# A change to a kernel

A Trainium2 kernel in Tile. Each change is traced through the code before it is run; then its result is given, and at the end why.

## The inputs

From the reference program:

~~~python
D_MODEL = 1024
BATCH = 1
SEQ = 1024
DEPTH = 1
DEC_BATCH = 1
DEC_SEQ = 64
PAST_LEN = 512
CHUNK = 64
N_HEADS_A = 16
N_KV_A = 4
HEAD_DIM_A = 64
GROUP_A = N_HEADS_A // N_KV_A
WINDOW = 128
WINDOW_CHUNKS = WINDOW // CHUNK
BAND = (WINDOW_CHUNKS + 1) * CHUNK
ROT_DIM = HEAD_DIM_A // 4
ROPE_THETA = 500000.0
WIDTH_A = N_HEADS_A * HEAD_DIM_A
KV_WIDTH_A = N_KV_A * HEAD_DIM_A
N_HEADS_B = 8
HEAD_DK_B = 128
HEAD_DV_B = 128
CONV_W = 4
QK_WIDTH_B = N_HEADS_B * HEAD_DK_B
WIDTH_B = N_HEADS_B * HEAD_DV_B
CONV_CH = 2 * QK_WIDTH_B + WIDTH_B
SPLITS = (WIDTH_A, KV_WIDTH_A, KV_WIDTH_A, WIDTH_A, CONV_CH, N_HEADS_B, N_HEADS_B, WIDTH_B, D_MODEL, D_MODEL)
D_IN = sum(SPLITS)
ALPHA = (2.0 * DEPTH) ** 0.25
BETA_INIT = (8.0 * DEPTH) ** -0.25
LN_EPS = 1e-5
RMS_EPS = 1e-6
L2_EPS = 1e-6
NEG_INF = -1e30
kernel_name = "hybrid_swa_sink_gated_deltanet_stream_step"
_first_inputs = setup_inputs
_narrow_inputs = setup_inputs
~~~

The reference program's inputs, by name, type and shape:

~~~text
x_prompt: float32 [1, 1024, 1024]
x_sample: float32 [1, 64, 1024]
cache_attn_k: float32 [1, 128, 4, 64]
cache_attn_v: float32 [1, 128, 4, 64]
state_conv: float32 [1, 3, 3072]
state_delta: float32 [1, 8, 128, 128]
w_in: float32 [1024, 8720]
attn_sinks: float32 [16]
conv_w: float32 [4, 3072]
a_log: float32 [8]
dt_bias: float32 [8]
delta_norm_w: float32 [128]
w_o_attn: float32 [1024, 1024]
w_o_delta: float32 [1024, 1024]
w_out: float32 [1024, 1024]
ln_g: float32 [1024]
ln_b: float32 [1024]
~~~

## The kernel

This version passes the check below. Parts that the changes do not touch are left out, as marked.

~~~python
import itertools
from contextlib import ExitStack, contextmanager, nullcontext
import numpy as np
import concourse.bacc as bacc
import concourse.bass as bass
import concourse.tile as tile
from concourse import mybir
from concourse.bass_utils import run_bass_kernel_spmd
F32 = mybir.dt.float32
F32R = mybir.dt.float32r
I32 = mybir.dt.int32
U8 = mybir.dt.uint8
AF = mybir.ActivationFunctionType
ALU = mybir.AluOpType
AX = mybir.AxisListType
PSUM = bass.MemoryType.PSUM
DRAM = bass.MemoryType.DRAM
D = 1024
SEQ = 1024
DEC = 64
NT = SEQ + DEC
KT = 8
PAST = 512
CH = 64
NCH = SEQ // CH + 1
NPAIR = 4
ALPHA = 2.0 ** 0.25
LN_EPS = 1e-5
RMS_EPS = 1e-6
L2_EPS = 1e-6
GROUPS = ((0, 384), (384, 384), (768, 320))
PBW = 8 * NT
EARLY, LATE, LATER = (0, 1, 2, 3, 4, 5, 6, 7), (2, 3, 4, 5, 6, 7, 0, 1), (4, 5, 6, 7, 0, 1, 2, 3)
KW = SEQ + 128 + DEC
HN = NT // 4
QUARTERS = tuple((i * HN, HN) for i in range(4))
SWAPMASK = [i + 8 if i % 16 < 8 else i - 8 for i in range(32)]
KSWAPMASK = [i + 8 if i < 8 else i - 8 if i < 16 else i for i in range(32)]
HS = (slice(0, 64), slice(64, 128))
SHORT = 2310
BLOCKS = (70000, 76000, 52000, 79000)
NORM = 11984
STEP = (2200, 2100, 1450)
PROD = 3672
UNIT = 8797
EDGE = False
READY = (4, 6)
GATES = (0, 1, 1, 0)
CGROUPS = ((0, 4), (4, 4), (8, 4), (12, 4), (16, 1))
class Build:
    def __init__(self, nc, tc, I, O):
        self.nc, self.tc, self.I, self.O = nc, tc, I, O
        self.n = 0
        self.order = EARLY
        self.hp = 0
        self.wn = 0
    def nm(self, s):
        self.n += 1
        return f"{s}_{self.n}"
    @contextmanager
    def urgent(self):
        tc = self.tc
        p = tc.cur_priority
        tc.cur_priority = self.hp
        yield
        self.hp = tc.cur_priority
        tc.cur_priority = p
    def t(self, pool, shape, tag, dt=F32, bufs=None):
        kw = {} if bufs is None else {"bufs": bufs}
        return pool.tile(shape, dt, tag=tag, name=self.nm(tag), **kw)
    def ps(self, shape=(128, 512)):
        return self.bgp.tile([128, 512], F32, tag="bg", name=self.nm("bg"), bufs=5)
    def pjt(self):
        return self.pjp.tile([128, 512], F32, tag="pj", name=self.nm("pj"), bufs=3)
    def split(self, hi, lo, raw, pin=False):
        i = self.nc.scalar.activation(hi, raw, AF.Copy)
        if pin:
            self.tc.keep_in_program_order(i)
        self.nc.vector.tensor_tensor(lo, raw, hi.bitcast(F32), ALU.subtract)
    def rsqrt(self, out, a, tag, w):
        nc = self.nc
        ti = self.t(self.tiny, [128, w], tag + "i", I32)
        tf = self.t(self.tiny, [128, w], tag + "f")
        m = out.shape[0]
        ti, tf = ti[:m], tf[:m]
        nc.vector.tensor_scalar(ti, a.bitcast(I32), 1, None, ALU.logical_shift_right)
        nc.vector.tensor_scalar(out.bitcast(I32), ti, -1.0, float(0x5F3759DF), ALU.mult, ALU.add)
        for _ in range(3):
            nc.vector.tensor_tensor(tf, out, out, ALU.mult)
            nc.vector.scalar_tensor_tensor(tf, tf, -0.5, a, ALU.mult, ALU.mult)
            nc.vector.scalar_tensor_tensor(out, tf, 1.5, out, ALU.add, ALU.mult)
    def mm(self, o, l, r, start=True, stop=True, skip=False):
        self.tc.keep_in_program_order(self.nc.tensor.matmul(o, l, r, start=start, stop=stop, skip_group_check=skip))
    def tr(self, o, x):
        self.tc.keep_in_program_order(self.nc.tensor.transpose(o, x, self.ident))
    def weave(self, chain, fill, scale=1.0):
        tc = self.tc
        need = 0
        base = tc.cur_priority
        lead, rest = base, base + 400_000
        for want in chain:
            lead = tc.cur_priority
            tc.cur_priority = rest
            need += want * scale
            while need > 0:
                n = next(fill, None)
                if n is None:
                    need = 0
                else:
                    need -= n
            rest = tc.cur_priority
            tc.cur_priority = lead
        tc.cur_priority = rest
    @staticmethod
    def drain(work):
        for _ in work:
            pass
    def weights(self, parts=1, also=None):
        nc = self.nc
        with self.urgent():
            raw = self.t(self.wp, [128, KT, 128], "wraw", bufs=2)
            hi = self.t(self.wp, [128, KT, 128], "whi", F32R, bufs=2)
            lo = self.t(self.wp, [128, KT, 128], "wlo", F32R, bufs=2)
            for i in range(parts):
                k = slice(i * KT // parts, (i + 1) * KT // parts)
                nc.sync.dma_start(raw[:, k], self.I["w_tiles"][self.wn][:, k])
                if also:
                    also(i)
            for i in range(parts):
                k = slice(i * KT // parts, (i + 1) * KT // parts)
                self.split(hi[:, k], lo[:, k], raw[:, k])
            self.wn += 1
        return hi, lo
    def mm3(self, ps, hi, lo, kt, a, n, first, last):
        xk = self.ring[kt]
        self.mm(ps, hi[:, kt, :], xk[:, 0, a : a + n], first, False)
        yield n
        self.mm(ps, hi[:, kt, :], xk[:, 1, a : a + n], False, False)
        yield n
        self.mm(ps, lo[:, kt, :], xk[:, 0, a : a + n], False, last)
        yield n
    def project(self, evac, edge=False, w=None, soon=False):
        hi, lo = w or self.weights()
        pss = [None] * 3
        if edge:
            for g, (a, n) in enumerate(GROUPS):
                pss[g] = self.ps() if bool(w) == EDGE else self.pjt()
            for i, kt in enumerate(self.order):
                for g, (a, n) in enumerate(GROUPS):
                    yield from self.mm3(pss[g][:, :n], hi, lo, kt, a, n, i == 0, i == KT - 1)
            with self.urgent():
                for g, (a, n) in enumerate(GROUPS):
                    evac(g, a, n, pss[g][:, :n])
        else:
            for g, (a, n) in enumerate(GROUPS):
                ps = self.pjt()
                for kt in range(KT):
                    yield from self.mm3(ps[:, :n], hi, lo, kt, a, n, kt == 0, kt == KT - 1)
                with self.urgent() if soon else nullcontext():
                    evac(g, a, n, ps[:, :n])
    def load_x(self):
        nc = self.nc
        raw = self.raw = [self.t(self.rp2, [128, NT], "ring2", bufs=12) for _ in range(KT)]
        self.ring = [self.t(self.rp, [128, 2, NT], "ring", F32R) for _ in range(KT)]
        self.w0 = []
        def load(k, a, n, q):
            q.dma_start(raw[k][:, a : a + n], self.I["xT"][k, :, a : a + n])
        with self.urgent():
            act = self.t(self.vb, [128, 8], "act")
            nc.gpsimd.memset(act[:, 0:1], 0.0)
            nc.scalar.activation(act[:, 0:1], act[:, 0:1], AF.Copy)
        for g, (a, n) in enumerate(GROUPS):
            def also(i):
                for k in (2 * i, 2 * i + 1):
                    load(k, a, n, nc.sync)
            if g < 2:
                self.w0.append(self.weights(4 if g == 0 else 2, also if g == 0 else None))
            with self.urgent():
                if g > 0:
                    for k in range(KT):
# ... lines 181 to 184 left out
    def fetch(self, src, raw, order=range(KT)):
        for kt in order:
            self.nc.sync.dma_start(raw[kt], src[kt])
    def refill(self, raw, src, order):
        self.order = order
        self.fetch(src, raw, [k for k in order if k < len(raw)])
        w = self.weights()
        raw = list(raw)
        while len(raw) < KT:
            raw.append(self.t(self.wp, [128, NT], "wraw", bufs=2))
            with self.urgent():
                self.fetch(src, raw, (len(raw) - 1,))
        self.reload(raw)
        return w
    def reload(self, raw):
        new = []
        for kt in self.order:
            with self.urgent():
                xk = self.t(self.rp, [128, 2, NT], "ring", F32R)
                self.split(xk[:, 0, :], xk[:, 1, :], raw[kt])
            new.append(xk)
        self.ring = [new[self.order.index(kt)] for kt in range(KT)]
    def consts(self):
        nc, I = self.nc, self.I
        cf = self.t(self.cp, [128, 2 * 128 + 2 * 64], "cf")
        nc.sync.dma_start(cf, I["cf"])
        c = lambda i: cf[:, i * 128 : (i + 1) * 128]
        self.ident, self.stru2 = c(0), c(1)
        self.later = self.t(self.cp, [128, 128], "later", F32R)
        nc.scalar.activation(self.later, self.stru2, AF.Copy)
        c = lambda i: cf[:, 256 + i * 64 : 256 + (i + 1) * 64]
        self.cmask, self.id64 = (c(i) for i in range(2))
        self.masks = self.t(self.cp, [128, 2, 32], "masks", U8)
        mf = self.t(self.vb, [128, 384], "rsh", bufs=2)[:, :64].rearrange("p (a b) -> p a b", a=2)
        nc.sync.dma_start(mf, I["masks"])
        nc.vector.tensor_copy(self.masks, mf)
        sm = self.t(self.cp, [128, 24 * 4 + 24 * 3 + 4 + 4 + 1 + 8 + 12], "sm")
        nc.sync.dma_start(sm, I["small"])
        self.convw = sm[:, 0:96].rearrange("p (t j) -> p t j", j=4)
        self.sconv = sm[:, 96:168].rearrange("p (t j) -> p t j", j=3)
        self.alog, self.dtb, self.dnw = sm[:, 168:172], sm[:, 172:176], sm[:, 176:177]
        self.sink = sm[:, 177:185].rearrange("p (g u) -> p g u", u=2)
        self.m4, self.m16, self.m32, self.m64 = sm[:, 185:189], sm[:, 189:191], sm[:, 191:195], sm[:, 195:197]
        self.nsink = self.t(self.cp, [128, 4, 2], "nsink")
        nc.vector.tensor_scalar(self.nsink, self.sink, -1.0, None, ALU.mult)
        self.ncv = self.t(self.cp, [128, 24, 2, 3], "ncv")
        self.cg = []
        for i in range(2):
            c = self.t(self.ws, [128, HN], "u", bufs=6)[:, :256]
            nc.sync.dma_start(c, I["cg"][:, i * 256 : i * 256 + 256])
            self.cg += [c[:, :128], c[:, 128:]]
    def sums_x(self):
        self.T = {}
        late, parts = [], []
        sub = lambda d, x, y: self.nc.gpsimd.tensor_tensor(d, x, y, ALU.subtract)
        for k in range(4):
            (b11, b12), (b21, b22) = (
                [x.rearrange("p (g h n) -> p h g n", g=2, h=2)[:, h] for h in range(2)] for x in (self.raw[k], self.raw[4 + k]))
            t3 = self.t(self.vb, [128, 2, HN], "t3")
            t4 = self.t(self.vb, [128, 2, HN], "t4", bufs=4)
            sub(t3, b22, b12)
            sub(b11, b12, b11)
            sub(b22, b22, b11)
            sub(t4, b21, b22)
            late.append(t4)
            yield
            for i, x in ((2, b22), (1, b11), (3, t3)):
                d = self.T[i, k] = self.t(self.rp2, [128, 2, 2, HN], "ring2", F32R, bufs=12)
                self.split(d[:, 0], d[:, 1], x, True)
            yield
        with self.urgent():
            self.place_last(late)
    def place_last(self, src):
        for k in range(4):
            d = self.ring[k].rearrange("p s (g h n) -> p s h g n", g=2, h=2)[:, :, 1]
            self.split(d[:, 0], d[:, 1], src[k])
    def restore_x(self):
        raws = []
        for j in range(2):
            raw = self.t(self.wp, [128, 2, 2, HN], "wraw", bufs=2)
            for k in range(2):
                src = self.I["xT"][2 * j + k].rearrange("p (g h n) -> p h g n", g=2, h=2)[:, 1]
                self.nc.sync.dma_start(raw[:, k], src)
            raws += [raw[:, 0], raw[:, 1]]
        with self.urgent():
            self.place_last(raws)
    def operand(self, name, k, g):
        if name[0] == "T" and name != "T4":
            d = self.T[int(name[1]), k]
            return d[:, 0, g], d[:, 1, g]
        kt, h = {"B11": (k, 0), "T4": (k, 1), "B21": (4 + k, 0), "B22": (4 + k, 1)}[name]
        c = slice((2 * g + h) * HN, (2 * g + h + 1) * HN)
        return self.ring[kt][:, 0, c], self.ring[kt][:, 1, c]
    def weights7(self):
        nc = self.nc
        out = []
        with self.urgent():
            raw = []
            for m in range(2):
                r = self.t(self.wp, [128, KT, 128], "wraw", bufs=2)
                nc.sync.dma_start(r, self.I["w_tiles"][self.wn + m])
                raw.append(r)
            self.wn += 2
            a11, a12, a21, a22 = (raw[m][:, 4 * k : 4 * k + 4] for m in range(2) for k in range(2))
            S = self.t(self.ws, [128, 2, 4, 128], "sums")
            s1, s2, s3, s4 = S[:, 0], S[:, 1], a21, a12
            sub = lambda d, x, y, op: nc.gpsimd.tensor_tensor(d, x, y, op)
            sub(s1, a21, a22, ALU.add)
            sub(s2, s1, a11, ALU.subtract)
            sub(s3, a11, a21, ALU.subtract)
            for i, x in enumerate((a11, a12, s2, s1, s3, a22, s4)):
                if i == 2:
                    sub(s4, a12, s2, ALU.subtract)
                pool, tag, bufs = ((self.wp, "whi", 2), (self.wp, "wlo", 2), (self.ws, "wx", 3))[(0, 1, 2, 0, 1, 2, 2)[i]]
                w = self.t(pool, [128, KT, 128], tag, F32R, bufs=bufs)
                self.split(w[:, :4], w[:, 4:], x)
                out.append((w[:, :4], w[:, 4:]))
        return out
    def product(self, ps, w, name, g, first, last):
        hi, lo = w
        for k in range(4):
            xh, xl = self.operand(name, k, g)
            for i, (l, r) in enumerate(((hi, xh), (hi, xl), (lo, xh))):
                self.mm(ps[:, :HN], l[:, k], r, first and k == 0 and i == 0, last and k == 3 and i == 2, True)
                yield HN
    def stream(self, jobs):
        nc = self.nc
        tail = None
        def keep(ps):
            u = self.t(self.ws, [128, HN], "u", bufs=6)
            with self.urgent():
                nc.scalar.activation(u, ps[:, :HN], AF.Copy)
            return u
        for wide, evac in jobs:
            W = self.weights7()
            for gs in ((0, 1),) if wide else ((0,), (1,)):
                cols = [(2 * g * HN, (2 * g + 1) * HN) for g in gs]
                bank = lambda: [self.ps() if i else self.pjt() for i in range(len(gs))]
                def both(banks, w, name, first, last, gs=gs, W=W):
                    for ps, g in zip(banks, gs):
                        yield from self.product(ps, W[w], name, g, first, last)
                A = bank()
# ... lines 327 to 330 left out
                B = bank()
                yield from both(B, 1, "B21", True, True)
                for ps, c, p in zip(B, cols, p1):
                    evac(0, c[0], ps[:, :HN], p)
                yield from both(A, 2, "T2", False, False)
                u2 = [keep(ps) for ps in A]
                C = bank()
# ... lines 338 to 340 left out
                for ps, c, u in zip(C, cols, u3):
                    evac(1, c[1], ps[:, :HN], u)
                def rest(evac=evac, both=both, cols=cols, A=A, C=C, u2=u2):
                    yield from both(A, 5, "T4", False, True)
                    for ps, c in zip(A, cols):
                        evac(1, c[0], ps[:, :HN], None)
                    yield from both(C, 6, "B22", False, True)
                    for ps, c, u in zip(C, cols, u2):
                        evac(0, c[1], ps[:, :HN], u)
                tail = rest()
        yield from tail
    def land(self, dst, ps, add):
        with self.urgent():
            if add is None:
                self.nc.scalar.activation(dst, ps, AF.Copy)
            else:
                self.nc.vector.tensor_tensor(dst, ps, add, ALU.add)
    def vab(self):
        nc, I = self.nc, self.I
        wt = []
        for k in (0, 4):
            wr = self.t(self.wp, [128, 4, 272], "wraw", bufs=2)
            parts = [self.t(pool, [128, 4, 272], tag, F32R, bufs=b)
                     for pool, tag, b in (((self.ws, "wx", 3), (self.ws, "wx", 3)) if k == 0 else ((self.ws, "wx", 3), (self.vb, "wt", 1)))]
            with self.urgent():
                nc.sync.dma_start(wr, I["w_vab"][k : k + 4].rearrange("k p c -> p k c"))
                self.split(*parts, wr)
            wt.append(parts)
        hi, lo = ([wt[kt // 4][s][:, kt % 4] for kt in range(KT)] for s in range(2))
        self.V = self.t(self.ap, [128, 9, 256], "V")
        abt = self.t(self.ap, [128, 9, 16], "abt")
        with self.urgent():
            rest = self.rest(self.t(self.wp, [128, KT, 128], "whi", F32R, bufs=2), self.ring)
        nc.vector.memset(abt, 0.0)
        for t in range(9):
            m = 128 if t < 8 else 64
            ps = self.pjt()
            o = ps[:m, :272]
            for kt in range(KT):
                if t < 8:
                    xh, xl = (self.ring[kt][:, s, t * 128 : t * 128 + m] for s in (0, 1))
                    self.mm(o, xh, hi[kt], kt == 0, False)
                    self.mm(o, xl, hi[kt], False, False)
                    self.mm(o, xh, lo[kt], False, kt == KT - 1)
                else:
                    self.mm(ps[:, :272], rest[:, kt], hi[kt], kt == 0, False)
                    self.mm(ps[:, :272], rest[:, kt], lo[kt], False, kt == KT - 1)
            with self.urgent():
                nc.scalar.activation(self.V[:m, t, :], ps[:m, :256], AF.Copy)
                nc.scalar.activation(abt[:m, t, :], ps[:m, 256:272], AF.Copy)
        with self.urgent():
            for dst, c in ((self.V, slice(0, 256)), (abt, slice(256, 272))):
                nc.vector.tensor_tensor(dst[:m, 8, :], ps[64:128, c], dst[:m, 8, :], ALU.add)
        return abt
    def plain(self, abt):
        nc = self.nc
        work = self.early()
        sums = self.sums_x()
        self.weave(self.gates(abt), work)
        for _ in sums:
            for _ in range(18):
                next(work, None)
        self.drain(work)
    def early(self):
        nc = self.nc
        for t in range(2):
            def ev(g, a, n, ps):
                th = self.t(self.vb, [128, 384], ("rraw", "rsh")[g % 2], bufs=2)[:, :n]
                nc.scalar.activation(th, ps, AF.Tanh, scale=0.5)
                nc.vector.scalar_tensor_tensor(th, th, 1.0, ps, ALU.add, ALU.mult)
                nc.sync.dma_start(self.zA[t, :, a : a + n], th)
            yield from self.project(ev, soon=True)
    def gates(self, abt):
        nc = self.nc
        swap, tri2, onelo, onehi = self.cg
        yield 24 * 384
        sw = self.ps()
        self.mm(sw[:, :144], swap, abt.rearrange("p t c -> p (t c)"))
        sw = sw[:, :144].rearrange("p (t c) -> p t c", c=16)
        scr = self.t(self.vb, [128, 384], "scr")
        gb = scr[:, 0:144].rearrange("p (t c) -> p t c", c=8)
        g4 = gb.rearrange("p (t two) c -> p t two c", two=2)
        nc.vector.tensor_copy(g4[0:64, :, 0, :], abt[0:64, :, 0:8])
        nc.vector.tensor_copy(g4[64:128, :, 0, :], sw[64:128, :, 8:16])
        nc.vector.tensor_copy(g4[0:64, :, 1, :], sw[0:64, :, 0:8])
        nc.vector.tensor_copy(g4[64:128, :, 1, :], abt[64:128, :, 8:16])
        gbr = gb.rearrange("p c k -> p k c")
        W = [128, 4, NCH]
        a, aa, ex = (scr[:, 144 + 68 * i : 212 + 68 * i].rearrange("p (k c) -> p k c", c=NCH) for i in range(3))
        g = a
        nc.vector.tensor_tensor(a, gbr[:, 0:4, :NCH], self.dtb[:, :, None].to_broadcast(W), ALU.add)
        nc.scalar.activation(aa, a, AF.Abs)
        nc.scalar.activation(ex, aa, AF.Exp, scale=-1.0)
        nc.scalar.activation(aa, ex, AF.Ln, bias=1.0)
        nc.vector.scalar_tensor_tensor(g, a, 0.0, aa, ALU.max, ALU.add)
        ea = scr[:, 348:352]
        nc.scalar.activation(ea, self.alog, AF.Exp)
        nc.vector.tensor_scalar(ea, ea, -1.0, None, ALU.mult)
        nc.vector.tensor_tensor(g, g, ea[:, :, None].to_broadcast(W), ALU.mult)
        self.ghi, self.glo = (self.t(self.cp, W, s, F32R) for s in ("ghi", "glo"))
        self.split(self.ghi, self.glo, g)
        be = self.t(self.cp, W, "beta")
        nc.scalar.activation(be, gbr[:, 4:8, :NCH], AF.Exp, scale=-1.0)
        nc.vector.tensor_scalar(be, be, 1.0, None, ALU.add)
        nc.vector.reciprocal(be, be)
        self.beta = be
        gf = g.rearrange("p a c -> p (a c)")
        yield 24 * 384
        ps = self.ps()
        cols = 4 * NCH
        for i, m in enumerate((tri2, self.stru2, onelo, onehi)):
            self.mm(ps[:, i * cols : (i + 1) * cols], m, gf)
        dec = self.t(self.cp, [128, 4, 4, NCH], "dec")
        nc.scalar.activation(dec.rearrange("p a b c -> p (a b c)"), ps[:, : 4 * cols], AF.Exp)
        self.egc, self.kd, egl0, egl1 = (dec[:, i] for i in range(4))
        self.egl = (egl0, egl1)
        self.negc = self.t(self.cp, W, "negc")
        nc.vector.tensor_scalar(self.negc, self.egc, -1.0, None, ALU.mult)
        self.egs = self.t(self.cp, W, "egs")
        for h in range(2):
            nc.vector.tensor_copy(self.egs[HS[h]], self.egc[HS[1 - h]])
    def rope(self, raw, sh, a, n, swap):
        nc = self.nc
        nc.vector.stream_shuffle(sh, raw, swap)
        nc.vector.tensor_tensor(raw, raw, self.cosT[:, a : a + n], ALU.mult)
        nc.vector.tensor_tensor(sh, sh, self.sinT[:, a : a + n], ALU.mult)
    def load_rope(self, pool, name):
        cs = self.t(pool, [128, 2, NT], "cs")
        self.nc.sync.dma_start(cs, self.I[name])
        self.cosT, self.sinT = cs[:, 0], cs[:, 1]
    def branch_a_keys(self):
        nc, I = self.nc, self.I
        self.load_rope(self.vb, "rope")
        def put(gp, src, dst):
            n = src.shape[-1]
            for s, part in enumerate(self.key_parts(src)):
                for hf in range(2):
                    nc.sync.dma_start(self.k_d[gp, :, 2 * s + hf, dst : dst + n], part[HS[hf]].bitcast(F32))
        for g, (a, n) in enumerate(GROUPS):
            for gp in range(2):
                ps = self.ps()[:, :n]
                for kt in range(KT):
                    self.drain(self.mm3(ps, *self.w0[gp], kt, a, n, kt == 0, kt == KT - 1))
                raw, sh = (self.t(self.vb, [128, 384], x, bufs=2)[:, :n] for x in ("rraw", "rsh"))
                nc.scalar.activation(raw, ps, AF.Copy)
                self.rope(raw, sh, a, n, KSWAPMASK)
                nc.vector.tensor_tensor(raw, raw, sh, ALU.add)
                w = min(n, SEQ - a)
                put(gp, raw[:, :w], a)
                if g == 2:
                    put(gp, raw[:, w:], SEQ + 128)
                    nc.sync.dma_start(self.O["o_nkp"][:, gp], raw[:, w - 128 : w])
                    nc.sync.dma_start(self.O["o_nks"][:, gp, 64:128], raw[:, w:])
        ck = self.t(self.vb, [128, 384], "rraw", bufs=2)[:, :256].rearrange("p (g n) -> p g n", g=2)
        nc.sync.dma_start(ck, I["cache_k"])
        for gp in range(2):
            put(gp, ck[:, gp], SEQ)
        nc.sync.dma_start(self.O["o_nks"][:, :, 0:64], ck[:, :, 64:128])
    def key_parts(self, src):
        n = src.shape[-1]
        parts = [self.t(self.vb, [128, 384], x, F32R, bufs=2)[:, :n] for x in ("khi", "klo")]
        self.split(*parts, src)
        return parts
    def load_keys(self, gp, c0, n):
        k = self.t(self.at, [128, 2, 2, 256], "keys", F32R, bufs=2)
        for half in HS:
            src = self.k_d[gp, :, :, c0 : c0 + n]
            self.nc.sync.dma_start(k[half].rearrange("p s h x -> p (s h) x")[:, :, :n].bitcast(F32), src)
        return k
    def front(self):
        nc = self.nc
        self.done = False
        def query(j):
            held = {}
            def ev(m, a, ps, add):
                g, h = divmod(a // HN, 2)
                first = (m, g) not in held
                if first:
                    held[m, g] = self.t(self.rq, [128, 2, 2 * HN], "qsp", F32R, bufs=4)
                q = held[m, g]
                parts = [q[:, s, h * HN : (h + 1) * HN] for s in range(2)]
                if j > 0 and add is None:
                    with self.urgent():
                        self.split(*parts, ps)
                else:
                    raw = self.t(self.rq, [128, HN], "rraw", bufs=4)
                    self.land(raw, ps, add)
                    if j == 0:
                        sh = self.t(self.rq, [128, HN], "rsh", bufs=2)
                        self.rope(raw, sh, a, HN, SWAPMASK)
                        nc.vector.tensor_tensor(raw, raw, sh, ALU.add)
                    self.split(*parts, raw)
                if not first:
                    for s in range(2):
                        dst = self.qd[s, 128 * j : 128 * j + 128].rearrange("p (c m i) -> p c m i", m=2, i=CH)[:, :, m]
                        w, c = q[:, s].bitcast(F32), 0 if g == 0 else 32
                        nc.sync.dma_start(dst[:, 9 * g : 9 * g + 8], w[:, c : c + 512].rearrange("p (c i) -> p c i", i=CH))
                        nc.sync.dma_start(dst[:, 8, c : c + 32], w[:, 512 - 16 * c : 544 - 16 * c])
            return ev
        def gate(dst, t, silu):
            def ev(m, a, ps, add):
                src = ps
                if add is not None:
                    src = self.t(self.gsp, [128, HN], "gs", bufs=5)
                    self.land(src, ps, add)
                th = self.t(self.gsp, [128, HN], "gs", bufs=5)
                with self.urgent():
                    nc.scalar.activation(th, src, AF.Tanh, scale=0.5)
                    if silu:
                        nc.vector.scalar_tensor_tensor(th, th, 1.0, src, ALU.add, ALU.mult)
                nc.sync.dma_start(dst[t + m, :, a : a + HN], th)
            return ev
        def jobs():
            yield True, query(0)
            yield True, gate(self.zA, 2, True)
            for j in range(1, 4):
                yield True, query(j)
            yield True, gate(self.zA, 4, True)
            yield True, gate(self.zA, 6, True)
            self.done = True
            for i in range(0, 16 - sum(GATES), 2):
                yield False, gate((self.gA, self.gB)[i // 8], i % 8, False)
        work = self.stream(jobs())
        while not self.done:
# ... lines 565 to 568 left out
    def gate_project(self, tiles):
        nc = self.nc
        for i in tiles:
            dst = (self.gA, self.gB)[i // 8]
            def ev(g, a, n, ps):
                th = self.t(self.mp, [128, 384], "gt", bufs=4)
                nc.scalar.activation(th[:, :n], ps, AF.Tanh, scale=0.5)
                nc.sync.dma_start(dst[i % 8, :, a : a + n], th[:, :n])
            yield from self.project(ev)
    def scores(self, cp, gp, u):
# ... lines 579 to 609 left out
        nc.vector.scalar_tensor_tensor(nm[:, :, :nb], mx[:, :, :nb], -0.125, ns, ALU.mult, ALU.min)
        nc.vector.tensor_tensor(es[:, :, :nb], nm[:, :, :nb], ns, ALU.subtract)
        nc.scalar.activation(es[:, :, :nb], es[:, :, :nb], AF.Exp)
        P = self.t(self.at, [128, 2, 384], "P", bufs=3)
# ... lines 614 to 624 left out
    def flip(self, cp, P):
        nc = self.nc
        PT = self.t(self.at, [128, 3, 2, 128], "PT", bufs=2)
        if cp == 0:
            parts = [(1, 128, 64), (2, 256, 128)]
        elif cp == 8:
            parts = [(0, 0, 128), (1, 128, 64)]
        else:
            parts = [(0, 0, 128), (1, 128, 128), (2, 256, 128)]
        for hf in range(2):
            ps = self.ps()
            for j, c0, w in parts:
                self.tr(ps[:w, j * 128 : (j + 1) * 128], P[:, hf, c0 : c0 + w])
            ev = nc.vector.tensor_copy if hf else nc.scalar.copy
            if 0 < cp < 8:
                ev(PT[:, :, hf, :], ps[:, :384].rearrange("p (j m) -> p j m", m=128))
            else:
                for j, c0, w in parts:
                    ev(PT[:w, j, hf, :], ps[:w, j * 128 : (j + 1) * 128])
        return PT
    def values(self, cp, gp, u, PT, o):
# ... lines 646 to 655 left out
        work = [(p is not full, b, i == 0, i == len(tl) - 1, hf, v, p, j)
                for b, tl in enumerate(terms) for i, (v, p, j) in enumerate(sorted(tl, key=lambda x: x[1] is not full)) for hf in range(2)]
        for _, b, first, last, hf, v, p, j in sorted(work, key=lambda x: x[:2]):
            g = 2 * gp + hf
            self.mm(o[b][HS[hf], 128 * u : 128 * u + 128], v[p, g * 64 : g * 64 + 64], PT[p, j, hf], first, last)
    def attention(self):
# ... lines 662 to 667 left out
        for i in range(len(units) + 3):
            if i > 2:
# ... lines 670 to 672 left out
                if u == 0:
                    o = [self.ps() for _ in range(n)]
                    z = self.t(self.at, [128, 4, 128], "z", bufs=2)[:, :, : 64 * n]
                    nc.sync.dma_start(z, self.zA[4 * gp : 4 * gp + 4, :, cols].rearrange("t p n -> p t n"))
                self.values(cp, gp, u, PT.pop(unit), o)
                if u == 1:
# ... lines 679 to 689 left out
    def pair_project(self, p, qkv):
        nc = self.nc
        self.order = LATER if p == 0 else EARLY
        for s in range(3):
            for h in range(2):
                ct = 8 * s + 2 * p + h
                prev = [None]
                def ev(g, a, n, ps, s=s, h=h, ct=ct, prev=prev):
                    pre = self.t(self.bp, [128, 390], "pre", bufs=2)
                    if g == 0:
                        nc.gpsimd.memset(pre[:, 0:3], 0.0)
                    else:
                        nc.gpsimd.tensor_copy(pre[:, 0:3], prev[0][:, 384:387])
                    if g < 2:
                        nc.scalar.activation(pre[:, 3 : 3 + n], ps, AF.Copy)
                        w = n
                    else:
                        nc.scalar.activation(pre[:, 3:259], ps[:, :256], AF.Copy)
                        nc.gpsimd.tensor_copy(pre[:, 259:262], self.sconv[:, ct, :])
                        nc.scalar.activation(pre[:, 262:326], ps[:, 256:320], AF.Copy)
                        w = 323
                        nc.gpsimd.tensor_copy(self.ncv[:, ct, 0, :], pre[:, 256:259])
                        nc.gpsimd.tensor_copy(self.ncv[:, ct, 1, :], pre[:, 323:326])
                    acc = self.t(self.bp, [128, 384], "acc", bufs=2)
                    th = self.t(self.mp, [128, 384], "gt", bufs=4)
                    cw = lambda j: self.convw[:, ct, j : j + 1]
                    nc.scalar.activation(acc[:, :w], pre[:, 0:w], AF.Copy, scale=cw(0))
                    for j in range(1, 4):
                        nc.vector.scalar_tensor_tensor(acc[:, :w], pre[:, j : j + w], cw(j), acc[:, :w], ALU.mult, ALU.add)
                    nc.scalar.activation(th[:, :w], acc[:, :w], AF.Tanh, scale=0.5)
                    for i, m in ((0, n),) if g < 2 else ((0, 256), (259, 64)):
                        c = (a + (i and 256)) // CH
                        cs = slice(c, c + m // CH)
                        o = qkv[1][:, cs, h] if s == 2 else qkv[0][:, cs, 4 * s + h + 1 - s]
                        v = lambda x: x[:, i : i + m].rearrange("p (c t) -> p c t", t=CH)
                        nc.vector.scalar_tensor_tensor(o, v(th), 1.0, v(acc), ALU.add, ALU.mult)
                        if s == 1:
                            nc.scalar.activation(qkv[0][:, cs, 3 * h], o, AF.Copy)
                    prev[0] = pre
                yield from self.project(ev, edge=p + s + h == 0, w=None if p + s + h else self.first)
                self.ready[p] += 1
    def zb_project(self, p):
        nc = self.nc
        for h in range(2):
            def ev(g, a, n, ps):
                th = self.t(self.mp, [128, 384], "gt", bufs=4)
                nc.scalar.activation(th[:, :n], ps, AF.Tanh, scale=0.5)
                nc.vector.scalar_tensor_tensor(th[:, :n], th[:, :n], 1.0, ps, ALU.add, ALU.mult)
                nc.sync.dma_start(self.zsd[2 * p + h, :, a : a + n], th[:, :n])
            last = p == NPAIR - 1
            yield from self.project(ev, edge=last and h == 1, soon=last)
    def logs(self, p, grp):
        c0, n = grp
        S = [128, n, 64]
        gm = []
        for g in (self.ghi, self.glo):
            t = self.t(self.bp, [128, 4, 64], "w1k", F32R, bufs=5)
            self.nc.gpsimd.tensor_tensor(t[:, :n], self.cmask[:, None, :].to_broadcast(S), g.bitcast(F32)[:, p, c0 : c0 + n, None].to_broadcast(S), ALU.mult)
            gm.append(t)
        return gm
    def decay(self, grp, gm):
        nc = self.nc
        n = grp[1]
        S = [128, n, 64]
        ps = self.ps()
        for i, t in enumerate(gm):
            self.mm(ps[:, : n * 64], self.later, t[:, :n].rearrange("p c i -> p (c i)"), i == 0, i == 1)
        dt = self.t(self.bp, [128, 4, 64], "w1k", bufs=5)
        nc.scalar.activation(dt[:, :n].rearrange("p c i -> p (c i)"), ps[:, : n * 64], AF.Exp)
        nc.gpsimd.tensor_tensor(dt[:, :n], dt[:, :n], self.cmask[:, None, :].to_broadcast(S), ALU.mult)
        return dt
    def products(self, grp, qkv, d, dt):
# ... lines 762 to 764 left out
        S = [128, n, 64]
# ... lines 766 to 776 left out
    def blocks(self, p, d):
        nc = self.nc
        MT = d["MT"]
        W = [128, NCH]
# ... lines 781 to 803 left out
        tf = w2()
        nc.gpsimd.memset(tf, 0.0)
        T = tf.rearrange("p (b i j) -> p b i j", b=2, j=16)
        for b in range(2):
            nc.gpsimd.memset(tf[:, 256 * b : 256 * b + 256 : 17], 1.0)
        tmp = w2().rearrange("p (b i j) -> p b i j", b=2, j=16)
        for i in range(1, 16):
# ... lines 811 to 819 left out
    def prep(self, p, grp, qkv, d, e):
# ... lines 821 to 824 left out
        MT = d["MT"]
        X, V = (self.t(self.bp, [128, 4, 32], s) for s in ("X", "V"))
        Y = self.t(self.bp, [128, 4, 32], "Y", bufs=2)
        U = self.t(self.bp, [128, 4, 128], "U", bufs=2)
        Q = [slice(32 * k, 32 * k + 32) for k in range(4)]
        def spread(dst, src, m, w):
            S = [128, n, m.shape[1], w]
            nc.gpsimd.tensor_tensor(dst[:, :n].rearrange("p c (b j) -> p c b j", j=w), src[:, :, None, :].to_broadcast(S),
                                    m[:, None, :, None].to_broadcast(S), ALU.mult)
        def mul(l, r, quads=(0, 1, 2, 3), shift=0):
            ps = self.ps()
            for i in range(n):
                for q in quads:
                    self.mm(ps[Q[q + shift], i * 32 : i * 32 + 32], l(q, i), r[Q[q], i, :])
            return ps[:, : n * 32].rearrange("p (c i) -> p c i", i=32)
        def turn(t):
            ps = self.ps()
            for i in range(n):
                self.tr(ps[:, i * 128 : (i + 1) * 128], t[:, c0 + i].rearrange("p h t -> p (h t)"))
            return ps[:, : n * 128].rearrange("p (c d) -> p c d", d=128)
        B = [128, n, 128]
# ... lines 846 to 850 left out
        yield SHORT
        y = mul(lambda q, i: MT[Q[q], c0 + i, 32 * (q % 2) : 32 * (q % 2) + 32], X)
        nc.scalar.activation(Y[:, :n], y, AF.Copy)
        yield SHORT
        zu = mul(lambda q, i: Y[Q[q], i, :], V)
        z = mul(lambda q, i: V[Q[q], i, :], Y)
        nc.vector.copy_predicated(X[:, :n], self.masks[:, 0, None, :].to_broadcast([128, n, 32]), z)
        nc.vector.copy_predicated(V[:, :n], self.masks[:, 1, None, :].to_broadcast([128, n, 32]), zu)
# ... lines 859 to 861 left out
        yield SHORT
        y = mul(lambda q, i: MT[Q[q], c0 + i, 32:64], X, (0, 2), 1)
        spread(U, V[:, :n], self.m32, 32)
        Y = self.t(self.bp, [128, 4, 32], "Y", bufs=2)
        for q in (1, 3):
            nc.scalar.activation(Y[Q[q], :n], y[Q[q]], AF.Copy)
        yield SHORT
        zu = mul(lambda q, i: Y[Q[q], i, :], V, (1, 3), -1)
        for q in (0, 2):
            nc.vector.tensor_copy(U[Q[q], :n, 32 * q + 32 : 32 * q + 64], zu[Q[q]])
# ... lines 872 to 877 left out
    def step(self, p, c, i, e, qkv, S, d, out):
        nc = self.nc
        qk = qkv[0]
        if S is not None:
# ... lines 882 to 885 left out
            R = self.t(self.bp, [128, 128], "R", bufs=2)
# ... lines 887 to 892 left out
        else:
            R = e["vs"][:, i]
# ... lines 895 to 919 left out
        nc.scalar.activation(junk, o, AF.Square, accum_out=d["sso"][:, c : c + 1])
        out.append(Sn)
        yield STEP[2]
    def ahead(self, p, qkv, d):
# ... lines 924 to 944 left out
    def steps(self, p, qkv, d):
# ... lines 946 to 949 left out
        for gi, (c0, n) in enumerate(CGROUPS):
# ... lines 951 to 953 left out
            for i in range(n):
                S = d["S0"] if gi == 4 else out[-1]
# ... lines 956 to 987 left out
                nc.scalar.activation(on[:, i], q2[:, c].rearrange("p h t -> p (h t)"), AF.Copy, scale=ro[:, c : c + 1])
            yield SHORT
            ps = self.ps()
            for i in range(n):
                self.tr(ps[:, i * 128 : (i + 1) * 128], on[:, i])
            for h in range(2):
                o = zv[:, h].rearrange("p (c t) -> p c t", t=64)
                nc.vector.scalar_tensor_tensor(o, ps[:, : n * 128].rearrange("p (c h t) -> p h c t", h=2, t=64)[:, 1 - h],
                                               self.dnw, o, ALU.mult, ALU.mult)
            nc.scalar.dma_start(self.prodB[hc].rearrange("h p m -> p h m"), zv)
            yield SHORT
        self.normed += 1
    @staticmethod
    def both(a, b):
        a = iter(a)
        for w in b:
            yield from itertools.islice(a, 2)
            yield w
        yield from a
    def out_a(self, w):
        nc = self.nc
        for t in range(8):
            def ev(g, a, n, ps):
                tg = self.t(self.mp, [128, 384], "gt", bufs=4)
                nc.sync.dma_start(tg[:, :n], self.gA[t, :, a : a + n])
                nc.vector.scalar_tensor_tensor(tg[:, :n], tg[:, :n], 1.0, ps, ALU.add, ALU.mult)
                nc.sync.dma_start(self.hA[t, :, a : a + n], tg[:, :n])
            yield from self.project(ev, edge=t in (0, 7), w=None if t else w)
    def out_b(self, w):
        nc = self.nc
        self.h = self.t(self.pl, [128, KT, NT], "pl")
        self.wo = self.t(self.pl, [128, KT, D], "pl", F32R), self.t(self.fp, [128, KT, D], "wolo", F32R)
        for t in range(8):
            def ev(g, a, n, ps):
                tg = self.t(self.mp, [128, 384], "gt", bufs=4)
                ha = self.t(self.fp, [128, 384], "ha", bufs=2)
                nc.sync.dma_start(ha[:, :n], self.hA[t, :, a : a + n])
                nc.sync.dma_start(tg[:, :n], self.gB[t, :, a : a + n])
                nc.vector.scalar_tensor_tensor(tg[:, :n], tg[:, :n], 1.0, ps, ALU.add, ALU.mult)
                nc.vector.tensor_tensor(self.h[:, t, a : a + n], ha[:, :n], tg[:, :n], ALU.add)
            if t:
                for kt in (t - 1,) if t < 7 else (6, 7):
                    with self.urgent():
                        raw = self.t(self.wp, [128, D], "wraw", bufs=2)
                        nc.sync.dma_start(raw, self.I["w_out"][kt])
                        self.split(self.wo[0][:, kt], self.wo[1][:, kt], raw)
            yield from self.project(ev, edge=t in (0, 7), w=None if t else w)
    def final(self):
        nc, I = self.nc, self.I
        whi, wlo = self.wo
        new = []
        for kt in range(KT):
            with self.urgent():
                xk = self.t(self.rp, [128, 2, NT], "ring", F32R)
                for a, n in ((0, NT),) if kt < KT - 1 else GROUPS:
                    self.split(xk[:, 0, a : a + n], xk[:, 1, a : a + n], self.h[:, kt, a : a + n])
            new.append(xk)
        rest = self.rest(self.t(self.wp, [128, KT, 128], "wlo", F32R, bufs=2), new)
        lng = self.t(self.pl, [128, 2, D], "pl")
        nc.sync.dma_start(lng, I["ln"])
        for t in (0, 1, 2, 3, 8, 4, 5, 6, 7):
# ... lines 1049 to 1053 left out
            first, last, half = t == 0, t == 7, t == 8
            parts = ((0, 512), (512, 256), (768, 256)) if last else ((0, 512), (512, 512))
            np_ = len(parts)
            pss = [self.ps() if first else self.pjt() for _ in parts]
            order = [(kt, i) for kt in range(KT) for i in range(np_)] if first else [(kt, i) for i in range(np_) for kt in range(KT)]
            for kt, i in order:
                c0, w = parts[i]
                cs = slice(c0, c0 + w)
                hh, hl = (new[kt][:, s, t * 128 : t * 128 + m] for s in (0, 1))
# ... lines 1063 to 1076 left out
    def rest(self, dst, ring):
        for kt in range(KT):
            self.nc.gpsimd.tensor_copy(dst[:, kt].rearrange("p (s n) -> p s n", s=2), ring[kt][:, :, NT - 64 :].bitcast(F32))
        return dst
    def layer_norm(self, t, m, r, st, lng, cuts):
# ... lines 1082 to 1084 left out
        ti = self.t(self.tiny, [128, 1], "rli", I32, bufs=2)[:m]
        keep = self.tc.keep_in_program_order if cuts > 1 else lambda i: i
        cols = [slice(i * D // cuts, (i + 1) * D // cuts) for i in range(cuts)]
        var = mv[:, 1:2]
        def center():
            for c in cols:
                keep(nc.vector.scalar_tensor_tensor(r[:m, c], r[:m, c], mv[:, 0:1], lng[:m, 0, c], ALU.subtract, ALU.mult))
                yield
        work = center()
# ... lines 1094 to 1098 left out
        for _ in range(3):
# ... lines 1100 to 1103 left out
        self.drain(work)
        halves = [slice(i * D // 2, (i + 1) * D // 2) for i in range(2)]
        for i, c in enumerate(halves):
            keep(nc.vector.scalar_tensor_tensor(r[:m, c], r[:m, c], rs, lng[:m, 1, c], ALU.mult, ALU.add))
            if cuts > 1:
# ... lines 1109 to 1131 left out
    def run(self):
        tc = self.tc
        with ExitStack() as es:
            pool = lambda name, **kw: es.enter_context(tc.tile_pool(name=name, bufs=1, **kw))
            self.cp = pool("cp")
            self.tiny = pool("tiny")
            self.rp = es.enter_context(tc.tile_pool(name="rp", bufs=8))
# ... lines 1139 to 1142 left out
            self.prodA, self.prodB, self.gA, self.gB, self.zsd, self.hA, self.zA = (
                dp.tile([8, 128, NT], F32, tag=s, name=s) for s in ("prodA", "prodB", "gA_d", "gB_d", "zs_d", "hA_d", "zA_d"))
            self.k_d = dp.tile([2, 64, 4, KW], F32, tag="k_d", name="k_d")
            self.qd = dp.tile([2, 512, 2 * NT], F32, tag="q_d", name="q_d")
            self.hp = tc.cur_priority
            tc.cur_priority = self.hp + 1_000_000
            scope = lambda name: tc.tile_pool(name=name, bufs=1)
            with scope("ap") as self.ap:
                with scope("rp2") as self.rp2, scope("ws") as self.ws:
                    with scope("vb") as self.vb:
                        self.load_x()
                        self.consts()
# ... lines 1155 to 1165 left out
            with tc.tile_pool(name="mp", bufs=1) as self.mp:
                with tc.tile_pool(name="plb", bufs=2) as self.plb:
                    with tc.tile_pool(name="bp", bufs=1) as self.bp:
# ... lines 1169 to 1183 left out
                with tc.tile_pool(name="plc", bufs=2) as self.pl:
                    with tc.tile_pool(name="fp", bufs=1) as self.fp:
                        self.drain(self.out_b(w))
                        self.final()
OUTS = {
# ... lines 1189 to 1196 left out
def q_channels():
    t = []
    for gp in range(2):
        for i in range(4):
            t.append(np.concatenate([np.arange(64) + 64 * (4 * (2 * gp + hf) + i) for hf in range(2)]))
    return t
def query_pairs():
    heads = lambda m: [4 * (2 * gp + hf) + 2 * u + m for gp in range(2) for u in range(2) for hf in range(2)]
    pick = lambda m, a, b: np.concatenate([64 * h + np.arange(a, b) for h in heads(m)])
    rest = [pick(m, 16, 64).reshape(3, 128) for m in range(2)]
    return [[pick(m, 0, 16) for m in range(2)]] + [[rest[m][j] for m in range(2)] for j in range(3)]
def tables():
# ... lines 1209 to 1225 left out
    same = (i[:, None] // 64) == (i[None, :] // 64)
    f = lambda a: np.asarray(a, np.float32)
    ident = np.eye(128, dtype=np.float32)
    swap = f(i[:, None] == (i[None, :] + 64) % 128)
# ... lines 1230 to 1241 left out
def kernel(x_prompt, x_sample, cache_attn_k, cache_attn_v, state_conv, state_delta, w_in, attn_sinks, conv_w,
# ... lines 1243 to 1261 left out
    tiles = [lay(w[:, np.concatenate(cols)], len(cols))]
# ... lines 1263 to 1274 left out
    ck = a(cache_attn_k)[0].reshape(128, 2, 2, 64).transpose(2, 3, 1, 0).reshape(128, 2, 128)
# ... lines 1276 to 1293 left out
    I = {k: nc.dram_tensor(k, v.shape, mybir.dt.from_np(v.dtype), kind="ExternalInput").ap() for k, v in ins.items()}
    O = {k: nc.dram_tensor(k, s, F32, kind="ExternalOutput").ap() for k, s in OUTS.items()}
# ... lines 1296 to 1305 left out
~~~

## The check

Each version is built for the chip and then run in the instruction-level simulator with its race detector on. The run must end, and the outputs must be finite and agree with the reference within bounds. A version can fail by a data race, a semaphore race, a deadlock, NaN or inf, wrong values, a read of memory that it has not written, or a refusal by the build. The simulator fills memory that was never written with NaN and refuses most reads of bytes that still belong to an earlier tile. Tile gives a tile its slot at its first write; tiles of one tag take their slots in the order in which the code first writes them, while other ready work may be reordered; a deadlock over slots is found when the kernel is built.

## Change 1, to the kernel above

~~~diff
--- before.py
+++ after.py
@@ -234,26 +234,30 @@
             nc.sync.dma_start(c, I["cg"][:, i * 256 : i * 256 + 256])
             self.cg += [c[:, :128], c[:, 128:]]
     def sums_x(self):
+        halves = lambda k: [self.raw[k].rearrange("p (g h n) -> p h g n", g=2, h=2)[:, h] for h in range(2)]
+        sub = lambda d, x, y: self.nc.gpsimd.tensor_tensor(d, x, y, ALU.subtract)
+        self.late, self.mid = [], []
+        with self.urgent():
+            for k in range(4):
+                (b11, b12), (b21, b22) = halves(k), halves(4 + k)
+                t4 = self.t(self.vb, [128, 2, HN], "t4", bufs=4)
+                sub(b11, b12, b11)
+                t3 = self.t(self.vb, [128, 2, HN], "t3") if k == 3 else b12
+                sub(t3, b22, b12)
+                sub(b22, b22, b11)
+                sub(t4, b21, b22)
+                self.late.append(t4)
+                self.mid.append(t3)
+    def split_sums(self):
         self.T = {}
-        late, parts = [], []
-        sub = lambda d, x, y: self.nc.gpsimd.tensor_tensor(d, x, y, ALU.subtract)
         for k in range(4):
-            (b11, b12), (b21, b22) = (
-                [x.rearrange("p (g h n) -> p h g n", g=2, h=2)[:, h] for h in range(2)] for x in (self.raw[k], self.raw[4 + k]))
-            t3 = self.t(self.vb, [128, 2, HN], "t3")
-            t4 = self.t(self.vb, [128, 2, HN], "t4", bufs=4)
-            sub(t3, b22, b12)
-            sub(b11, b12, b11)
-            sub(b22, b22, b11)
-            sub(t4, b21, b22)
-            late.append(t4)
-            yield
-            for i, x in ((2, b22), (1, b11), (3, t3)):
+            (t1, _), (_, t2) = ([self.raw[j].rearrange("p (g h n) -> p h g n", g=2, h=2)[:, h] for h in range(2)] for j in (k, 4 + k))
+            for i, x in ((2, t2), (1, t1), (3, self.mid[k])):
                 d = self.T[i, k] = self.t(self.rp2, [128, 2, 2, HN], "ring2", F32R, bufs=12)
                 self.split(d[:, 0], d[:, 1], x, True)
-            yield
+                yield
         with self.urgent():
-            self.place_last(late)
+            self.place_last(self.late)
     def place_last(self, src):
         for k in range(4):
             d = self.ring[k].rearrange("p s (g h n) -> p s h g n", g=2, h=2)[:, :, 1]
@@ -371,6 +375,7 @@
         abt = self.t(self.ap, [128, 9, 16], "abt")
         with self.urgent():
             rest = self.rest(self.t(self.wp, [128, KT, 128], "whi", F32R, bufs=2), self.ring)
+        self.sums_x()
         nc.vector.memset(abt, 0.0)
         for t in range(9):
             m = 128 if t < 8 else 64
@@ -395,10 +400,9 @@
     def plain(self, abt):
         nc = self.nc
         work = self.early()
-        sums = self.sums_x()
         self.weave(self.gates(abt), work)
-        for _ in sums:
-            for _ in range(18):
+        for _ in self.split_sums():
+            for _ in range(8):
                 next(work, None)
         self.drain(work)
     def early(self):
@@ -408,7 +412,7 @@
                 th = self.t(self.vb, [128, 384], ("rraw", "rsh")[g % 2], bufs=2)[:, :n]
                 nc.scalar.activation(th, ps, AF.Tanh, scale=0.5)
                 nc.vector.scalar_tensor_tensor(th, th, 1.0, ps, ALU.add, ALU.mult)
-                nc.sync.dma_start(self.zA[t, :, a : a + n], th)
+                nc.gpsimd.dma_start(self.zA[t, :, a : a + n], th)
             yield from self.project(ev, soon=True)
     def gates(self, abt):
         nc = self.nc
@@ -471,6 +475,8 @@
     def branch_a_keys(self):
         nc, I = self.nc, self.I
         self.load_rope(self.vb, "rope")
+        self.ck = self.t(self.vb, [128, 2, 128], "ck")
+        nc.sync.dma_start(self.ck, I["cache_k"])
         def put(gp, src, dst):
             n = src.shape[-1]
             for s, part in enumerate(self.key_parts(src)):
@@ -491,8 +497,7 @@
                     put(gp, raw[:, w:], SEQ + 128)
                     nc.sync.dma_start(self.O["o_nkp"][:, gp], raw[:, w - 128 : w])
                     nc.sync.dma_start(self.O["o_nks"][:, gp, 64:128], raw[:, w:])
-        ck = self.t(self.vb, [128, 384], "rraw", bufs=2)[:, :256].rearrange("p (g n) -> p g n", g=2)
-        nc.sync.dma_start(ck, I["cache_k"])
+        ck = self.ck
         for gp in range(2):
             put(gp, ck[:, gp], SEQ)
         nc.sync.dma_start(self.O["o_nks"][:, :, 0:64], ck[:, :, 64:128])
@@ -1009,7 +1014,7 @@
         for t in range(8):
             def ev(g, a, n, ps):
                 tg = self.t(self.mp, [128, 384], "gt", bufs=4)
-                nc.sync.dma_start(tg[:, :n], self.gA[t, :, a : a + n])
+                (nc.sync if t else nc.scalar).dma_start(tg[:, :n], self.gA[t, :, a : a + n])
                 nc.vector.scalar_tensor_tensor(tg[:, :n], tg[:, :n], 1.0, ps, ALU.add, ALU.mult)
                 nc.sync.dma_start(self.hA[t, :, a : a + n], tg[:, :n])
             yield from self.project(ev, edge=t in (0, 7), w=None if t else w)
~~~

### Trace

1. The hunks, in order.
 - `sums_x` becomes a plain method run under `urgent()`. It does the GpSimd subtractions for all four k at once, keeps `self.late` and `self.mid`, and allocates `t3` only for k == 3. For the other k the third sum goes into `b12`.
 - `split_sums` is a generator that makes the twelve "ring2" tiles, yields after each and then calls `place_last`.
 - `vab` calls `self.sums_x()` after `rest`.
 - `plain` takes 8 steps of `work` per yield instead of 18.
 - `early` stores zA from `nc.gpsimd`.
 - `branch_a_keys` loads the cache keys into a new tag "ck" of `vb`, [128, 2, 128], and no longer uses "rraw" for them.
 - `out_a` loads gA for t == 0 from `nc.scalar`.

2. Are the in-place sums still the same values? Old order: t3 = b22 - b12, b11 = b12 - b11, b22 = b22 - new b11, t4 = b21 - new b22. New order: `sub(b11, b12, b11)` reads b12 while it is still x. `sub(t3, b22, b12)` then reads both originals, and for k < 3 it overwrites b12. After that, `sub(b22, b22, b11)` and `sub(t4, b21, b22)` never read b12. All four results match. Each operation is elementwise over one partition range, and where it works in place the output equals an input element for element. The GpSimd warning about consecutive instructions concerns partitions that another core wrote; here each core reads only its own partitions.

3. Does `split_sums` pick the right halves? `(t1, _)` is h = 0 of raw[k], which holds the new b11. `(_, t2)` is h = 1 of raw[4+k], the new b22. `self.mid[k]` is b12 of raw[k], or t3 for k = 3. The keys (2, k), (1, k), (3, k) match the old loop, and each view is [128, 2, 272] as `d[:, 0]` is.

4. Does any printed line read raw b12 after it is overwritten? `vab`, `early` and the keys read `self.ring`, and `restore_x` reloads from `I["xT"]`. The ring splits of `load_x` (partly left out) precede the sums in code order, so Tile orders them as WAR. The printed lines of `run` do not show every call between, but all the printed consumers use the ring.

5. Can the "ring2" slots lock up? There are 12 slots: raw holds 8, so 4 are spare. In order:
 - T2,0, T1,0, T3,0 and T2,1 take the spares. T2,0 frees raw4, T3,0 frees raw0, T2,1 frees raw5.
 - T1,1 takes raw4. T3,1 takes raw0 and frees raw1.
 - T2,2 takes raw5 and frees raw6. T1,2 takes raw1.
 - T3,2 takes raw6, since its source still sits in raw2, and then frees raw2.
 - T2,3 takes raw2 and frees raw7. T1,3 takes raw7 and frees raw3, because mid[3] is the separate t3.
 - T3,3 takes raw3.
 Every demand meets a slot already freed. Does this need free-pool allocation rather than fixed rotation? Under rotation the old version's T2,2 would have claimed raw2 before T1,2 had read it, so allocation is from the free pool. The accessors of a released raw include an unpinned DVE subtract, but its inputs are ready by then.

6. Does `place_last` overwrite ring columns that `early` still has to read? This is the place where 18 became 8. `early` has 2 tiles × 3 groups × 8 kt × 3 = 144 yields. `gates` yields 24 * 384 twice. Group 0 supplies 24 steps of 384, group 1 another 24, so `weave` consumes 48 and leaves 96. `split_sums` yields 12 times and 12 × 8 = 96. Each matmul is issued before its own yield, so the 96th `next` issues the very last matmul. Only then does the generator resume into `place_last`. What remains for `drain` is the last `evac`, which reads only `ps`. The count is exact with no margin: one step fewer would have left a matmul reading T4 in place of x. Every ring read precedes the overwrite in code order, so Tile's WAR wait holds the overwrite.

7. Can that last `evac` after an urgent `place_last` deadlock? `place_last` waits for the matmuls. They wait for a "pj" slot three groups back, whose evac was traced earlier. No edge returns.

8. Do the early subtractions block GpSimd? "t4" has 4 buffers for 4 tiles and "t3" has one tile, so neither waits for a slot. The subtractions wait on raw's loads and ring splits. The `rest` copies precede them and need the ring.

9. Is the GpSimd store legal? It copies F32 to F32 from SBUF to DRAM with no transpose. The Trainium skill's DMA page lets GpSimd issue plain copies by software descriptor generation. Each descriptor row is 1536 bytes, 128 of them. `th` is written by DVE, and Tile's semaphores order the store after it, the slot's next write after the store, and attention's read of `zA` after it too. The same page says queues do not order DMAs; here completion semaphores do.

10. Does "ck" still fit, and does the descriptor ring have room? The scope with `vb`, bytes per partition:
 - rp: 8 × 8704 = 69632.
 - rp2: 12 × 4352 = 52224.
 - ws: u 6528 + sums 4096 + wx 13056 = 23680.
 - wp: 8704 + 8192 + 8192 = 25088.
 - ap: 9216 + 576 = 9792.
 - cp: about 6048 with padding.
 - vb: act 32, rsh 3072, rraw 3072, scr 1536, t3 2176, t4 8704, khi/klo 6144, cs 8704, wt 4352, ck 1024 = 38816.
 The sum is 225280 plus the small `tiny` pool, against 229376 physical. Before the change it was 224256, already above the 208 KiB that would remain after a 16 KiB descriptor carveout. So the carveout must be set smaller in `kernel`, whose construction lines are left out. The sum leaves at most 4096 bytes for tiny and any ring, and the actual limit cannot be formed. This remains a possible build refusal, not a shown one.

11. Who writes "ck" before its reads? `nc.sync.dma_start(self.ck, I["cache_k"])` fills all [128, 2, 128]. `put(gp, ck[:, gp], SEQ)` reads [128, 128], and the output store reads columns 64:128. The tag has one tile, so it waits for nothing. Removing the last "rraw" use only shortens that rotation.

12. Does the scalar-queue load in `out_a` race or lock? `tg` is "gt" with 4 buffers, first written in code order. gA[0] comes from stores issued in `front`, and the DRAM tile dependency brings a completion wait. ACT can wait on these, but the tanh instructions that produce gA and the older "gt" users come earlier in the dependence order, so no cycle forms.

13. Weighing. The riskiest new access is `place_last` over ring columns that `early` reads. It closes by `for _ in range(8)` with twelve yields: 48 + 96 = 144. The slot chain closes through `if k == 3 else b12`. No printed line shows a fault; the residual doubt is the space left for "ck" and for GpSimd descriptors. The forecast is that it passes.

Verdict before the run: it passes the check (chance of passing: 80 in 100).

### Result

The version passed the check. It also gave the right result on a Trainium2 chip.

## Why change 1 passed

A near version deadlocked:

~~~text
DeadlockException: Deadlock detected!
Tile ring2_132_1032 (needed by I-1033, InstActivation from kernel.py::76) is waiting for a slot of tag 'ring2' of pool 'rp2' (bufs=12); all of that tag's slots are held by ring2_110_885, ring2_113_901, ring2_114_912, ring2_115_923, ring2_121_945, ring2_122_956, ring2_123_967, ring2_126_983, ring2_127_994, ring2_128_1005, ring2_131_1021, ring2_4_99.
Tile wraw_207_1564 (needed by I-1565, InstDMACopy from kernel.py::287) is waiting for a slot of tag 'wraw' of pool 'wp' (bufs=2); all of that tag's slots are held by wraw_169_1272, wraw_170_1274.
[cut]
~~~

From that version to this one:

~~~diff
--- before.py
+++ after.py
@@ -237,5 +237,5 @@
         halves = lambda k: [self.raw[k].rearrange("p (g h n) -> p h g n", g=2, h=2)[:, h] for h in range(2)]
         sub = lambda d, x, y: self.nc.gpsimd.tensor_tensor(d, x, y, ALU.subtract)
-        self.late = []
+        self.late, self.mid = [], []
         with self.urgent():
             for k in range(4):
@@ -243,13 +243,15 @@
                 t4 = self.t(self.vb, [128, 2, HN], "t4", bufs=4)
                 sub(b11, b12, b11)
-                sub(b12, b22, b12)
+                t3 = self.t(self.vb, [128, 2, HN], "t3") if k == 3 else b12
+                sub(t3, b22, b12)
                 sub(b22, b22, b11)
                 sub(t4, b21, b22)
                 self.late.append(t4)
+                self.mid.append(t3)
     def split_sums(self):
         self.T = {}
         for k in range(4):
-            (t1, t3), (_, t2) = ([self.raw[j].rearrange("p (g h n) -> p h g n", g=2, h=2)[:, h] for h in range(2)] for j in (k, 4 + k))
-            for i, x in ((2, t2), (1, t1), (3, t3)):
+            (t1, _), (_, t2) = ([self.raw[j].rearrange("p (g h n) -> p h g n", g=2, h=2)[:, h] for h in range(2)] for j in (k, 4 + k))
+            for i, x in ((2, t2), (1, t1), (3, self.mid[k])):
                 d = self.T[i, k] = self.t(self.rp2, [128, 2, 2, HN], "ring2", F32R, bufs=12)
                 self.split(d[:, 0], d[:, 1], x, True)
~~~

The place most likely to break is the last "ring2" request in `split_sums`. The tag has 12 slots: eight hold raw and four are spare, and twelve split tiles must be made. A slot must be free before a tile's first write, and a raw tile is released only after its last reader. The rule that tiles take slots at first write is stated under "The check". The release chain comes from the code.

For k below 3, keeping the third sum in `b12` is harmless: T3,0 takes a spare, T3,1 the slot of raw[0] and T3,2 that of raw[6]. At k = 3 only raw[3] is left when T3,3 asks. The line `t3 = self.t(self.vb, [128, 2, HN], "t3") if k == 3 else b12` moves the source out of raw[3], so the T1,3 split is its last reader and the slot comes free.

The near version wrote `sub(b12, b22, b12)` for every k. Its message shows ring2_132_1032 waiting while the eleven earlier split tiles and ring2_4_99 hold the slots. By name order, and as the only raw tile that the chain leaves unreleased, ring2_4_99 is raw[3], whose b12 the waiting split itself must read: a tile waiting for its own source. The "wraw" line is likely a consequence. The kernel before the change kept every third sum in "t3".

The trace in hindsight. Step 5 decided it. Its chain recounts correctly, down to "T1,3 takes raw7 and frees raw3", and the near version's list of holders agrees with it.

Three side remarks are false; the one in step 6 is given below. Step 9: "Each descriptor row is 1536 bytes"; group 2 has n = 320, so its rows are 1280 bytes. Step 11: "Removing the last "rraw" use"; `early` still takes "rraw" from `vb`.

Step 6 recounts: 144 steps, 48 in `weave`, then 12 × 8 = 96. Its "no margin: one step fewer would have left a matmul reading T4" is false: `place_last` writes `self.ring[k]` only for k in range(4), while the last 12 matmuls of `early` read kt 4 to 7, so the count has 12 steps to spare.

Step 10's 225280 bytes recount correctly, but the limit rested on left-out lines of `kernel`; the pass settles that "ck" and the GpSimd stores fit. Steps 4 and 12 also leaned on left-out lines of `run`, `load_x` and `front`.

To carry over. When results are kept in place inside tiles whose slots the next tiles of the same tag must reuse, follow the free slots to the last request and check that its source does not sit in the only slot still to be released.
